# A change to a kernel

A Trainium2 kernel in raw Bass. Each change is traced through the code before it is run; then its result is given, and at the end why.

## The inputs

From the reference program:

~~~python
D_MODEL = 1024
BATCH = 1
SEQ = 512
DEPTH = 1
DEC_BATCH = 8
DEC_SEQ = 1
PAST_LEN = 2048
PAGE_SIZE = 128
N_Q_HEADS = 8
N_KV_HEADS = 2
Q_PER_KV = N_Q_HEADS // N_KV_HEADS
HEAD_DIM = 64
WINDOW = 128
Q_BLOCK = 128
N_BUCKETS = 32
MAX_DISTANCE = 128
N_DELTA_HEADS = 4
DK = 128
DV = 128
CONV_W = 4
CHUNK = 64
N_KEYS = 128
N_EXPERTS = N_KEYS * N_KEYS
PEER_HEADS = 8
PEER_KEY_DIM = 256
PEER_HALF = PEER_KEY_DIM // 2
PEER_TOPK = 16
PEER_BLOCK = 256
RMS_EPS = 1e-6
N_ADA = 6
ATTN_Q_W = N_Q_HEADS * HEAD_DIM
ATTN_KV_W = N_KV_HEADS * HEAD_DIM
DELTA_QK_W = N_DELTA_HEADS * DK
DELTA_V_W = N_DELTA_HEADS * DV
CONV_DIM = 2 * DELTA_QK_W + DELTA_V_W
IN_WIDTHS = (ATTN_Q_W, ATTN_KV_W, ATTN_KV_W, CONV_DIM, N_DELTA_HEADS, N_DELTA_HEADS, DELTA_V_W, D_MODEL, D_MODEL)
IN_W = sum(IN_WIDTHS)
kernel_name = 'hybrid_swa_gdn_peer_step'
~~~

The reference program's inputs, by name, type and shape:

~~~text
x_prompt: float32 [1, 512, 1024]
x_sample: float32 [8, 1, 1024]
cache_swa_k: float32 [1, 8, 128, 2, 64]
cache_swa_v: float32 [1, 8, 128, 2, 64]
state_conv: float32 [1, 8, 3, 1536]
state_delta: float32 [1, 8, 4, 128, 128]
c_prompt: float32 [1, 1024]
c_sample: float32 [8, 1024]
rel_bias: float32 [32, 8]
w_ada: float32 [1, 1024, 6144]
b_ada: float32 [1, 6144]
g_pre_mix: float32 [1, 1024]
g_post_mix: float32 [1, 1024]
g_pre_ffn: float32 [1, 1024]
g_post_ffn: float32 [1, 1024]
w_in: float32 [1, 1024, 4872]
attn_sinks: float32 [1, 8]
w_conv: float32 [1, 4, 1536]
a_log: float32 [1, 4]
dt_bias: float32 [1, 4]
delta_norm: float32 [1, 128]
w_att_out: float32 [1, 512, 1024]
w_delta_out: float32 [1, 512, 1024]
w_out: float32 [1, 1024, 1024]
w_query: float32 [1, 1024, 2048]
sub_keys: float32 [1, 2, 128, 128]
expert_u: float32 [1, 16384, 1024]
expert_v: float32 [1, 16384, 1024]
~~~

## The kernel

This version passes the check below. Parts that the changes do not touch are left out, as marked.

~~~python
from contextlib import ExitStack
from collections import namedtuple
import numpy as np
import concourse.bass as bass
from concourse import mybir
ALU = mybir.AluOpType
ACT = mybir.ActivationFunctionType
AX = mybir.AxisListType
F32 = mybir.dt.float32
U32 = mybir.dt.uint32
P = 128
D = 1024
KT = D // P
SEQ = 512
NT = SEQ // P
NB = 8
HQ, HD = 8, 64
HG = 4
DH = 4
CT_N = 12
WIN = 128
NAT_W = 264
PH = 8
TOPK = 16
NKEY = 128
SLOTS = 7
NQ = 4
EPS = 1e-6
NEG = -1e30
C_ID, C_LE, C_GT, C_ONE, C_LVL, C_IOTA, C_P8, C_8P, C_E4 = 0, 128, 256, 384, 512, 1408, 1424, 1432, 1560
C_W = 1592
K_CONV, K_DN, K_SINK, K_ALOG, K_DT, K_SINKS = 0, 48, 49, 57, 61, 65
K_W = 66
NCOND = 1 + NB
CHUNK = 4
ADA, CONV, QRY_IN, ZED, GATES, BRANCH, QUERY = 0, 48, 60, 64, 68, 84, 92
B_ADA1 = 16
BEHIND, AHEAD = [1] * CT_N + [2] * 4, [1, 2] * DH
def stream_order():
    later = iter(range(B_ADA1, 48))
    order = list(range(B_ADA1))
    for i in range(16):
        order += [CONV + i] + [next(later) for _ in range(BEHIND[i])]
    for m in range(2 * DH):
        order += [next(later) for _ in range(AHEAD[m])] + [ZED + m]
    order += list(range(GATES + 4, BRANCH + 8))
# ... lines 47 to 53 stand in the diff
def loads(n):
    return PLACE[:n + 1].count(PLACE[n])
UNITS = [(t, h) for t in range(NT - 1) for h in range(PH)] + [(NT, 0)] + [(NT - 1, h) for h in range(PH)]
TICKS = [(u, t, h, k) for u, (t, h) in enumerate(UNITS) for k in range(8 if t < NT else 4)]
# ... lines 58 to 64 left out
        return TICKS[i - behind][1]
    return None
# ... lines 67 to 78 stand in the diff
    def __call__(self, ins, sem=None):
        sem = self.own if sem is None else sem
# ... lines 81 to 84 left out
    def __init__(self, eng, banks, full, free, before=0):
        self.eng, self.banks, self.full, self.free, self.n, self.before = eng, banks, full, free, before, before
# ... lines 87 to 96 left out
class Paced:
    def __init__(self, work):
        self.work, self.n = work, 0
    def until(self, n):
        while self.n < n:
            next(self.work)
            self.n += 1
    def finish(self):
        for _ in self.work:
            raise ValueError("more segments than are counted")
def build(nc, I, O):
    with ExitStack() as ctx:
# ... lines 109 to 112 left out
        consts = sb("consts", [P, C_W])
# ... lines 114 to 121 left out
        delta = sb("delta", [P, 512])
# ... lines 123 to 125 left out
        def at(lo, *shape):
            v = arena[:, lo:lo + int(np.prod(shape))]
            if len(shape) == 2:
                v = v.rearrange("p (a b) -> p a b", b=shape[1])
            if len(shape) == 3:
                v = v.rearrange("p (a b c) -> p a b c", b=shape[1], c=shape[2])
            return v
        RING0, REP0, SC0, EG0, HIT0, LANE0 = 0, 14336, 18432, 22528, 23552, 24576
        XA0, HA0, G20 = 25856, 27904, 29952
        HT0, CT0, QT0, Z0, NAT0, KK0, W0, R0 = 30976, 33088, 36256, 37312, 38368, 39160, 39416, 43512
        ring = [at(RING0 + 2 * D * i, 2 * D) for i in range(SLOTS)]
# ... lines 137 to 149 left out
        S = at(LANE0 + 664, 2, NQ, 32)
# ... lines 151 to 154 left out
        x_a, h2_a = at(XA0, 2, D), at(HA0, 2, D)
        x_b, h2_b = at(HT0, 3, D), at(HT0 + 3 * D, 3, D)
        t1 = h2_a[:, 0, :]
        def x_of(t):
            return x_a[:, t, :] if t < 2 else x_b[:, t - 2, :]
        def h2_of(t):
            return h2_a[:, t, :] if t < 2 else h2_b[:, t - 2, :]
        wplace = [at(D * i, D) for i in range(4)] + [at(20992, D)] + [at(W0 + D * i, D) for i in range(4)]
# ... lines 163 to 173 stand in the diff
        zT_ = [at(Z0, DH, w) for w in WIDE]
        gaT_ = [at(16384, KT, WIDE[0]), at(R0, KT, WIDE[1])]
        gbT_ = [at(18496, KT, WIDE[0]), at(R0 + 2112, KT, WIDE[1])]
        odT_ = [at(CT0 + 8 * w, DH, w) for w in WIDE]
        nat, kT = at(NAT0, 3, NAT_W), at(KK0, 2 * P)
# ... lines 179 to 195 stand in the diff
        h2sb, s_g2, scs = at(W0, D), at(W0 + D, D), at(W0 + 2 * D, 2, NKEY)
        def sm(lo, n):
            return small[:, lo:lo + n]
        ssx, rstd, eps, eps128 = sm(0, 8), sm(8, 8), sm(16, 1), sm(17, 1)
# ... lines 200 to 211 left out
        bank = [ctx.enter_context(nc.psum_tensor(f"bank{i}", [P, 512], F32)) for i in range(4)]
        fbank = [ctx.enter_context(nc.psum_tensor(f"fbank{i}", [P, 512], F32)) for i in range(2)]
# ... lines 214 to 220 stand in the diff
            rstd_ready xn_ready hT_ready conv_in conv_out silu_out nat_ready qT_ready kT_ready gx_ready beta_ready g_ready
            sq_ready rn_ready l2_done z_ready nm_ready exp_done prob_ready probT_ready att_done ex_ready mg_ready E_ready
            lm_ready a2_ready wt_ready S_ready r_ready vn_ready qs_ready o_ready orms_ready on_ready od_done gates_ready merged_ready
            mx_ready ms_ready mr_ready h2_ready h2T_ready qry_ready sc_ready""".split()
        s = namedtuple("Semaphores", names)(*(sem(n) for n in names))
        counted = dict(wout_in=32, ss_ready=2, rms_ready=2, rstd_ready=2,
# ... lines 227 to 230 left out
                       merged_ready=8, mx_ready=4, ms_ready=4, mr_ready=4, h2_ready=2, h2T_ready=1, qry_ready=16, sc_ready=8)
        Counts = namedtuple("Counts", list(counted))
        BEFORE = [Counts(*[0] * len(counted)), Counts(**counted)]
        w_full = [sem(f"w_full{i}") for i in range(9)]
        ring_in = [sem(f"ring_in{i}") for i in range(SLOTS)]
        ring_used = [sem(f"ring_used{i}") for i in range(SLOTS)]
        dbanks, abanks = [bank[0:2] + fsum, bank[0:2]], [bank[2:4], bank[2:4]]
        def rows(i):
            return slice(0, P if i < 2 else NB)
        def span(i):
            return slice(i * P, i * P + (P if i < 2 else NB))
        block = ctx.enter_context(nc.Block())
        @block.gpsimd
        def _(pool):
            def row(lo, n):
                return bass.AP(tensor=I["rows"].tensor, offset=lo, ap=[[0, NCOND], [1, n]])
            pool.dma_start(cT[:, :, :], I["cT"]).then_inc(s.cT_in, 16)
            pool.dma_start(xin[:, 0:2, :], I["x"][0:2 * P, :].rearrange("(t p) d -> p t d", p=P)).then_inc(s.x_in, 16)
            pool.dma_start(consts[:, :], I["consts"]).then_inc(s.consts_in, 16)
            pool.dma_start(brow1, row(0, 2 * D)).then_inc(s.rows_in, 16)
            pool.dma_start(grow, row(6 * D, 4 * D)).then_inc(s.rows_in, 16)
            pool.dma_start(onehot[:, :], I["onehot"]).then_inc(s.consts_in, 16)
            pool.dma_start(cols[:, :], I["cols"]).then_inc(s.cols_in, 16)
            pool.dma_start(relx[0:32, :], I["rel"]).then_inc(s.cols_in, 16)
            pool.dma_start(brow2, row(2 * D, 4 * D)).then_inc(s.brow_in, 16)
            pool.dma_start(skt[:, :, :], I["skt"]).then_inc(s.skt_in, 16)
            pool.dma_start(x_a, I["x"][0:2 * P, :].rearrange("(t p) d -> p t d", p=P)).then_inc(s.xr_in, 16)
            for cache, win in (("kc", "ks"), ("vc", "vs")):
                pool.dma_start(O[win][:, 0:WIN - 1, :], I[cache][:, 1:WIN, :]).then_inc(s.win_out, 16)
            pool.wait_ge(s.hT_ready, 4)
            pool.dma_start(wnat, I["wnat"]).then_inc(s.wnat_in, 16)
# ... lines 262 to 268 stand in the diff
            pool.dma_start(I["mod"], mrow2).then_inc(s.mod_out, 16)
            pool.wait_ge(s.mod_out, 16)
            pool.dma_start(v_g2, bass.AP(tensor=I["mod"].tensor, offset=3 * D, ap=[[0, P], [1, D]])).then_inc(s.g2_in, 16)
            pool.wait_ge(s.od_done, 2)
            for i, v in enumerate((v_g1, v_s2, v_a2)):
                pool.dma_start(v, bass.AP(tensor=I["mod"].tensor, offset=i * D, ap=[[0, P], [1, D]])).then_inc(s.mod_in, 16)
            pool.wait_ge(s.h2_ready, 2)
            n = 0
            for i, (u, t, h, k) in enumerate(TICKS):
# ... lines 278 to 286 left out
                for j in (2 * (k % 2), 2 * (k % 2) + 1):
                    if n >= SLOTS:
                        pool.wait_ge(ring_used[n % SLOTS], n // SLOTS)
                    c = 4 * j + k // 2 if t < NT else 4 * (k // 2) + j
                    pool.indirect_dma_start(ring[n % SLOTS], None, I["euv"],
                                            bass.IndirectOffsetOnAxis(cur[:, u % 2, c:c + 1], 0)).then_inc(ring_in[n % SLOTS], 16)
                    n += 1
        @block.scalar
        def _(act):
# ... lines 296 to 304 left out
            def group(g):
                N, W, n_parts = BEFORE[g], WIDE[g], PARTS[g]
                hT, ct, qT, zT, gaT, gbT, h2T, qry = hT_[g], ct_[g], qT_[g], zT_[g], gaT_[g], gbT_[g], h2T_[g], qry_[g]
                attT = qT
                aring = Ring(act, abanks[g], s.aring_full, s.aring_free, aring_n[0])
                def empty(dst, cols_from=slice(0, 512), rows_=slice(0, P), func=ACT.Copy, **kw):
                    b = aring.to_read()
                    src = b[rows_, cols_from]
                    if len(dst.shape) == 3:
                        src = src.rearrange("p (a q) -> p a q", q=dst.shape[2])
                    step(A(dst, src, func, **kw), s.aring_free)
                gate_at = [0]
# ... lines 317 to 323 stand in the diff
                for i in range(n_parts):
                    step(A(rstd[rows(i), i:i + 1], ssx[rows(i), i:i + 1], ACT.Sqrt, bias=eps[rows(i), :], scale=1.0 / D), s.rms_ready)
# ... lines 326 to 333 left out
                for m in range(CT_N):
# ... lines 335 to 341 left out
                    if g:
                        if m == 0:
                            act.wait_ge(s.cst_in, 16)
# ... lines 345 to 351 left out
                act.wait_ge(s.conv_out, N.conv_out + CT_N)
# ... lines 353 to 376 left out
                gt_, gt2, be = gtmp[:, 0:n_parts, :], gtmp2[:, 0:n_parts, :], beta[:, 0:n_parts, :]
# ... lines 378 to 382 left out
                for m in range(2 * DH):
                    if m >= 2:
                        act.wait_ge(s.l2_done, N.l2_done + m - 1)
                    empty(rnb_[g][:, m % 2, :], slice(0, W), func=ACT.Sqrt,
                          bias=eps128 if m < DH else eps, scale=float(P) if m < DH else 1.0)
# ... lines 388 to 397 left out
                for i in range(2):
# ... lines 399 to 404 left out
                    act.wait_ge(s.nm_ready, N.nm_ready + i + 1)
# ... lines 406 to 408 left out
                    for h in range(4, HQ):
                        step(A(prob[:, h, lo:256], prob[:, h, lo:256], ACT.Exp, bias=nm8[:, h:h + 1], accum_out=sm8[:, h:h + 1]))
# ... lines 411 to 416 stand in the diff
                        if half:
                            act.sem_inc(s.probT_ready, 1)
# ... lines 419 to 425 left out
                else:
                    for f in range(2):
                        empty(probT[:, 4 * f:4 * f + 4, :])
                    act.sem_inc(s.kTs_ready, 1)
# ... lines 430 to 433 left out
                    act.wait_ge(s.nm_ready, N.nm_ready + 3)
# ... lines 435 to 480 left out
                if g:
# ... lines 482 to 485 left out
                    act.sem_inc(s.sa_ready, 1)
                    yield
                    yield
                    empty(sdv[2], slice(0, 32), func=ACT.Sqrt, bias=eps, scale=1.0 / P)
                    act.sem_inc(s.sa_ready, 1)
# ... lines 491 to 499 stand in the diff
                    act.sem_inc(s.gates_ready, 2)
                    yield
                else:
                    act.sem_inc(s.gates_ready, 2)
# ... lines 504 to 511 stand in the diff
                    i = k // 2
                    step(A(rstd[rows(i), i:i + 1], ssx[rows(i), i:i + 1], ACT.Sqrt, bias=eps[rows(i), :], scale=1.0 / D), s.mr_ready)
                if g == 0:
# ... lines 515 to 526 left out
                    yield
# ... lines 528 to 534 stand in the diff
                    for i in range(3):
# ... lines 536 to 550 left out
                def scores(quarter):
                    for t in range(2 - g):
                        if g:
                            act.wait_ge(s.eg_ready, unit_of(0, PH - 1) + 1)
                        empty(sc[t][:, quarter * 512:(quarter + 1) * 512])
                        act.sem_inc(s.sc_ready, 1)
                act.wait_ge(s.h2_ready, N.h2_ready + n_parts)
# ... lines 558 to 600 left out
            work = Paced(front())
# ... lines 602 to 607 left out
            for i, (u, t, h, k) in enumerate(TICKS):
# ... lines 609 to 612 left out
                if t == 2 and k == 5 and h < 4:
                    act.wait_ge(s.eg_ready, unit_of(1, PH - 1) + 1)
# ... lines 615 to 618 left out
                for j in (2 * (k % 2), 2 * (k % 2) + 1):
# ... lines 620 to 622 left out
                    if q >= 2:
                        act.wait_ge(ring_used[(n - 8) % SLOTS], (n - 8) // SLOTS + 1)
                    if t < NT:
                        c0, wide = 32 * (NQ * j + k // 2), 32
                    else:
                        c0, wide = NB * (NQ * (k // 2) + j), NB
                    A(S[:, q % 2, j, 0:wide], E4g[:, u % 2, c0:c0 + wide], ACT.Copy, scale=gel[:, q % 2, j:j + 1]).then_inc(s.diag_ready, 1)
# ... lines 630 to 635 stand in the diff
                    act.wait_ge(ring_used[(n - 1) % SLOTS], (n - 1) // SLOTS + 1)
                    for e in range(2):
                        step(A(t1[r, e * 512:(e + 1) * 512], fsum[e][r, :], ACT.Copy))
# ... lines 639 to 645 stand in the diff
        def _(pe):
# ... lines 647 to 649 left out
            def mm(out, lhsT, rhs, first=True, last=True):
                return pe.matmul(out, lhsT, rhs, start=first, stop=last)
# ... lines 652 to 656 left out
            def block_before_used(ins):
                if stream[0] > 1:
                    ins.then_inc(s.w_used, 1)
# ... lines 660 to 687 left out
            def group(g):
                N, W, n_parts = BEFORE[g], WIDE[g], PARTS[g]
                hT, ct, qT, zT, gaT, gbT, h2T, qry, odT = hT_[g], ct_[g], qT_[g], zT_[g], gaT_[g], gbT_[g], h2T_[g], qry_[g], odT_[g]
# ... lines 691 to 921 left out
                if g:
# ... lines 923 to 935 stand in the diff
                    b = dring.to_fill()
                    mm(b[:, 0:32], ones, sdv[5]).then_inc(s.dring_full, 1)
# ... lines 938 to 942 left out
                    pe.wait_ge(s.sn_ready, 1)
# ... lines 944 to 947 left out
                    pe.wait_ge(s.sn_ready, 2)
                    b = aring.to_fill()
                    mm(b[:, 0:32], ones, sdv[10]).then_inc(s.aring_full, 1)
                    yield
                    yield
                    for h in range(DH):
                        pe.wait_ge(s.vd_ready, h + 1)
                        for e in range(2):
                            b = dring.to_fill()
                            mm(b[:, :], kn8[:, h * P:(h + 1) * P], vd_[h % 2].rearrange("p b d -> p (b d)")[:, e * 512:(e + 1) * 512]).then_inc(s.dring_full, 1)
# ... lines 958 to 964 left out
                for m in range(KT):
# ... lines 966 to 972 left out
                        last.then_inc(s.dring_full, 1)
                    yield
                def mix(i, e):
                    pe.wait_ge(s.merged_ready, N.merged_ready + KT)
# ... lines 977 to 983 stand in the diff
                        for e in range(2):
                            mix(i, e)
                            yield
                    yield
# ... lines 988 to 994 stand in the diff
                    for _ in range(9):
                        yield
                for i in range(2):
                    pe.wait_ge(s.h2_ready, N.h2_ready + i + 1)
# ... lines 999 to 1001 left out
                if g:
                    pe.wait_ge(s.h2_ready, N.h2_ready + 3)
# ... lines 1004 to 1006 left out
                    last.then_inc(s.aring_full, 1)
                    yield
                def scores(quarter):
                    pe.wait_ge(s.qry_ready, N.qry_ready + 4 * quarter + 4)
                    for t in range(2 - g):
# ... lines 1012 to 1015 left out
                        last.then_inc(s.aring_full, 1)
# ... lines 1017 to 1048 left out
            def replicate(t):
                pe.wait_ge(s.h2_ready, t + 1)
# ... lines 1051 to 1057 left out
            work = Paced(front())
            work.until(SEGS_BEFORE)
            select(0)
            replicate(0)
            n = 0
# ... lines 1063 to 1083 stand in the diff
                    pe.wait_ge(s.qry_ready, 4 * PH)
                    b = fring.to_fill()
# ... lines 1086 to 1094 left out
        def _(sp):
            N = BEFORE[1]
            def load(n):
                if PLACE[n] in PLACE[:n]:
                    sp.wait_ge(s.w_used, n - PLACE[:n][::-1].index(PLACE[n]))
                sp.dma_start(wplace[PLACE[n]], I["wstream"][STREAM[n]]).then_inc(w_full[PLACE[n]], 16)
            for n in range(N_FIRST):
                if n == N_EARLY - 8:
                    sp.wait_ge(s.mod_out, 16)
                    for e in range(2):
                        sp.dma_start(wout[0][e], I["wout"][:, :, e * 512:(e + 1) * 512]).then_inc(s.wout_in, 16)
                if n == N_EARLY:
# ... lines 1107 to 1121 stand in the diff
            sp.dma_start(O["convp"], carry[:, :, :]).then_inc(s.small_out, 16)
            sp.wait_ge(s.conv_s, 2)
            sp.dma_start(O["convs"], cso).then_inc(s.small_out, 16)
            sp.wait_ge(s.nat_ready, N.nat_ready + 3)
            for c0, win, last in ((0, "ks", "kp"), (P, "vs", "vp")):
# ... lines 1127 to 1178 stand in the diff
            step = Steps(dve, s.dve_step)
            TT, TS, STT, TTR = dve.tensor_tensor, dve.tensor_scalar, dve.scalar_tensor_tensor, dve.tensor_tensor_reduce
# ... lines 1181 to 1215 left out
            def group(g):
                N, W, n_parts = BEFORE[g], WIDE[g], PARTS[g]
                hT, ct, qT, zT, gaT, gbT, odT = hT_[g], ct_[g], qT_[g], zT_[g], gaT_[g], gbT_[g], odT_[g]
# ... lines 1219 to 1262 left out
                    yield
                if g:
# ... lines 1265 to 1271 stand in the diff
                        if i < 3:
                            step(TT(cs, cs, tmp, ALU.add))
# ... lines 1274 to 1431 left out
                for ch in range(2):
                    cs = slice(4 * ch, 4 * ch + 4)
# ... lines 1434 to 1453 left out
                normed(1)
                yield
# ... lines 1456 to 1462 stand in the diff
                        if n == 0:
                            step(made)
# ... lines 1465 to 1469 left out
                    dve.wait_ge(s.sa_ready, 1)
# ... lines 1471 to 1486 left out
                    dve.wait_ge(s.sa_ready, 2)
                    step(recip(rr, rr))
                    step(TT(oo, oo, rr, ALU.mult))
                    step(STT(odT[:, :, 2 * P:W], three(oo, NB), cols[:, K_DN:K_DN + 1], zT[:, :, 2 * P:W], ALU.mult, ALU.mult), s.od_done)
                    yield
                    def state(h):
# ... lines 1493 to 1511 stand in the diff
                        yield
                dve.wait_ge(s.gates_ready, N.gates_ready + 2)
# ... lines 1514 to 1520 left out
                def square_part(src, r, i):
                    step(TTR(junk2[r, :], src, src, 1.0, 0.0, ALU.mult, ALU.add, ssx[r, i:i + 1]), s.ms_ready)
# ... lines 1523 to 1543 stand in the diff
                    yield
# ... lines 1545 to 1553 left out
                    yield
# ... lines 1555 to 1561 stand in the diff
                        yield
# ... lines 1563 to 1640 left out
            def gate_pattern(u):
                dve.wait_ge(s.egs_ready, u + 1)
                if u >= 2:
                    dve.wait_ge(s.diag_ready, 2 * [x[0] for x in TICKS].index(u - 1))
                if UNITS[u][0] < NT:
                    g_ = egs[:, u % 2, :].rearrange("p (j e k) -> p j e k", e=2, k=4)[:, :, 1, :]
                    TT(E4g[:, u % 2, :].rearrange("p (j k m) -> p j k m", k=4, m=32), bc(g_, 3, 32),
                       bc(bc(consts[:, C_E4:C_E4 + 32], 1, 4), 1, 4), ALU.mult).then_inc(s.E4g_ready, 1)
                else:
                    TT(E4g[:, u % 2, 0:64].rearrange("p (k m) -> p k m", m=NB), bc(egs[:, u % 2, 8:16], 2, NB),
                       bc(consts[:, C_P8:C_P8 + NB], 1, 8), ALU.mult).then_inc(s.E4g_ready, 1)
            def square_sum(t):
                r = slice(0, P if t < NT else NB)
                dve.wait_ge(s.f_out, ORDER.index(t) + 1)
                TTR(t2[r, :], t1[r, :], t1[r, :], 1.0, 0.0, ALU.mult, ALU.add, ssx[r, 7:8]).then_inc(s.fs_ready, 1)
                dve.wait_ge(s.fs_ready, ORDER.index(t) + 1)
# ... lines 1657 to 1663 stand in the diff
                dve.wait_ge(s.fr_ready, ORDER.index(t) + 1)
                step(recip(rstd[r, 7:8], rstd[r, 7:8]))
                step(STT(t1[r, :], t1[r, :], rstd[r, 7:8], g2[r, :], ALU.mult, ALU.mult))
                TT(x_of(t)[r, :], x_of(t)[r, :], t1[r, :], ALU.add).then_inc(s.y_ready, 1)
            work = Paced(front())
# ... lines 1669 to 1674 left out
            for i, (u, t, h, k) in enumerate(TICKS):
                if t == NT and k == 0:
                    dve.wait_ge(s.h2sb_ready, 1)
                for j in (2 * (k % 2), 2 * (k % 2) + 1):
                    if t < NT and h == 0 and k < 2:
                        dve.wait_ge(s.rep_ready, 8 * t + 2 * j + 2)
                    if n >= 2 * NQ:
                        dve.wait_ge(s.gelu_done, n - 2 * NQ + 1)
                    dve.wait_ge(ring_in[n % SLOTS], 16 * (n // SLOTS + 1))
                    uh = ring[n % SLOTS][:, 0:D]
                    TTR(uh, uh, rep[j] if t < NT else h2sb, 1.0, 0.0, ALU.mult, ALU.add,
                        dot[:, n // NQ % 2, j:j + 1]).then_inc(s.dots_done, 1)
# ... lines 1687 to 1700 left out
def layout(a):
# ... lines 1702 to 1705 left out
    pair = [h * HD + i for g in range(HG) for h in (g, g + HG) for i in range(HD)]
# ... lines 1707 to 1751 left out
def kernel(**inputs):
# ... lines 1753 to 1757 left out
    ins = {k: nc.dram_tensor("in_" + k, v.shape, F32, kind="ExternalInput").ap() for k, v in arrays.items()}
    ins["skew"] = nc.dram_tensor("skew", (HQ, P, 384), F32, kind="Internal").ap()
    ins["mod"] = nc.dram_tensor("mod", (NCOND, 4 * D), F32, kind="Internal").ap()
# ... lines 1761 to 1771 left out
~~~

## The check

Each version is built for the chip and then run in the instruction-level simulator with its race detector on. The run must end, and the outputs must be finite and agree with the reference within bounds. A version can fail by a data race, a semaphore race, a deadlock, NaN or inf, wrong values, a read of memory that it has not written, or a refusal by the build. The simulator fills memory that was never written with NaN and refuses most reads of bytes that still belong to an earlier tile.

## Change 1, to the kernel above

~~~diff
--- before.py
+++ after.py
@@ -47,7 +47,7 @@
     early = len(order)
     order += list(range(QUERY, QUERY + 16))
     first = len(order)
-    order += list(range(CONV, QUERY + 16))
+    order += list(range(CONV, GATES)) + list(range(GATES + 8, BRANCH)) + list(range(GATES, GATES + 8)) + list(range(BRANCH, QUERY + 16))
     return order, early, first
 STREAM, N_EARLY, N_FIRST = stream_order()
 PLACE = [n % 5 if n < N_EARLY else 5 + (n - N_EARLY) % 4 for n in range(len(STREAM))]
@@ -67,12 +67,18 @@
 def unit_of(t, h):
     return UNITS.index((t, h))
 SEGS_BEFORE = 110
-SEGS_ALL = 281
-PACE = 1.55
+PACE = 110
+WEIGHTS = ([9] * 8 + [10, 4, 8] + [5] * 5 + [9] * 12 + [8, 8] + [9] * 7 + [4, 4, 8] + [11] * 4 + [8] * 4 + [4]
+           + [7, 7, 10, 7, 12, 6, 6, 10] * 2 + [6] * 7 + [4, 7, 7, 6, 13, 13, 5, 13] + [8, 14] * 6
+           + [8, 6, 14, 10, 8, 14, 5, 6] + [8] * 4 + [10] * 5 + [9] * 16 + [8] + [9] * 8
+           + [9] * 12 + [5, 12, 9] * 3 + [7] * 3 + [9] * 16 + [5] + [6, 6])
+WOVEN = 110
 def due(i):
-    if i < 0:
-        return SEGS_BEFORE
-    return min(SEGS_ALL, SEGS_BEFORE + int((i + 1) * PACE))
+    reach = sum(WEIGHTS) * min(1, (i + 1) / WOVEN)
+    n = 0
+    while n < len(WEIGHTS) and sum(WEIGHTS[:n + 1]) <= reach + 1e-6:
+        n += 1
+    return SEGS_BEFORE + n
 class Steps:
     def __init__(self, eng, own):
         self.eng, self.own, self.n = eng, own, {}
@@ -163,11 +169,12 @@
         mrow1, brow1 = at(16384, 2 * D)[0:NCOND], at(18432, 2 * D)[0:NCOND]
         brow2, grow, mrow2 = at(4096, 4 * D)[0:NCOND], at(8192, 4 * D)[0:NCOND], at(12288, 4 * D)[0:NCOND]
         bext = at(20608, 384)[0:HQ]
-        wout = [[at(4096, KT, 512), at(8192, KT, 512)], [at(W0, KT, 512), at(W0, KT, 512)]]
+        MIX_W = [512, 256]
+        wout = [[at(4096, KT, 512), at(8192, KT, 512)], [at(W0 + 2048 * (e % 2), KT, 256) for e in range(4)]]
         WIDE = [2 * P, 2 * P + NB]
         PARTS = [2, 3]
-        xin = at(R0, 3, D)
-        junk, junk2 = at(Z0, D), at(R0, D)
+        xin = at(CT0, 3, D)
+        junk, junk2 = at(HT0, D), at(R0, D)
         hT_ = [at(HT0, KT, w) for w in WIDE]
         ct_ = [at(CT0, CT_N, w) for w in WIDE]
         qT_ = [at(QT0, 4, w) for w in WIDE]
@@ -179,17 +186,19 @@
         wnat = at(R0 + 3072, KT, NAT_W)
         ubuf = at(R0 + 5184, 2, 3 + 2 * P)
         us = at(R0 + 5702, CT_N, NB, 4)
-        cso = at(R0 + 1056, CT_N * NB, 3)
-        sqb_, rnb_ = [at(R0, 2, w) for w in WIDE], [at(R0 + 528, 2, w) for w in WIDE]
+        cso = at(R0 + 5184, CT_N * NB, 3)
+        sqb_, rnb_ = [at(R0 + 4096, 2, w) for w in WIDE], [at(R0 + 4096 + 528, 2, w) for w in WIDE]
         bias, prob, probT = at(R0, HQ, 256), at(R0 + 2048, HQ, 256), at(R0 + 4096, 2 * HQ, P)
-        keyc, valc = at(R0, NB, P), at(R0 + 1024, NB, P)
-        kdec, vb, ATc, Lc, Wc, Tc = (at(R0 + 1024 * i, 2, 512) for i in range(6))
-        mgt = at(R0 + 4096, 2, 512)
+        keyc, valc = at(W0, NB, P), at(W0 + 1024, NB, P)
+        kdec, vb, ATc, Wc, Lc, Tc = (at(R0 + 1024 * i, 2, 512) for i in range(6))
+        mgt = at(R0 + 3072, 2, 512)
         Lm, A2, E1, E2 = (at(W0 + 1024 * i, 2, 512) for i in range(4))
-        sdel = at(R0, DH, NB, P)
-        vd_ = [at(R0 + 4096 + 1024 * i, NB, P)[0:NB] for i in range(2)]
-        kn8, vn8 = at(W0, 512)[0:NB], at(W0 + 512, 512)[0:NB]
-        sdv = [at(W0 + 1024 + 32 * i, 32) for i in range(13)]
+        sdel = [at(R0 + 4096, 2, NB, P), at(R0, 2, NB, P)]
+        vd_ = [at(R0 + 2048 + 1024 * i, NB, P)[0:NB] for i in range(2)]
+        kn8, vn8 = at(NAT0, 512)[0:NB], at(NAT0 + 512, 512)[0:NB]
+        sdv = [consts[:, C_LVL + 32 * i:C_LVL + 32 * i + 32] for i in range(13)]
+        sgx = consts[:, C_LVL + 96:C_LVL + 160]
+        s_g1, s_a2, s_s2 = x_a[0:NB, 0, :], h2_a[0:NB, 1, :], at(R0 + 1024, D)[0:NB]
         v_g1, v_a2, v_s2 = (at(R0 + 2112 + D * i, D) for i in range(3))
         h2T_ = [at(Z0, KT, WIDE[0]), at(Z0 - 8, KT, WIDE[1])]
         qry_ = [at(R0, 2 * PH, w) for w in WIDE]
@@ -214,7 +223,7 @@
         fsum = [ctx.enter_context(nc.psum_tensor(f"fsum{i}", [P, 512], F32)) for i in range(2)]
         names = """fring_full fring_free w_used consts_in cols_in cT_in skt_in rows_in brow_in mrow_ready mrows_ready
             mod_out g2_in silu_c rels_ready ext_ready ext_out kvc_ready us_ready cst_in conv_s win_out row_out keyc_in valc_in
-            sdel_in kTs_ready lt_ready sg_ready sa_ready sp_ready sn_ready vd_ready sd_ready sg2_in small_out delta_out
+            sdel_in kTs_ready lt_ready sg_ready sa_ready sp_ready sn_ready vd_ready sd_ready sg2_in small_out delta_out delta_out_b sdel_in_b
             sc3_ready scs_ready best_ready gexp_ready eg_ready egs_ready cur_ready E4g_ready rep_ready h2sb_ready
             dots_done gelu_done diag_ready f_out fs_ready fr_ready y_ready out_y dve_step act_step
             dring_full dring_free aring_full aring_free x_in x_in_b xr_in xr_in_b wnat_in wnat_in_b bias_in bias_in_b wout_in mod_in mod_in_b ss_ready rms_ready
@@ -262,7 +271,6 @@
             pool.wait_ge(s.ext_ready, 1)
             pool.dma_start(I["skew"], bext.unsqueeze(1).to_broadcast([HQ, P, 384])).then_inc(s.ext_out, 16)
             pool.wait_ge(s.ext_out, 16)
-            pool.wait_ge(s.l2_done, 2 * DH)
             pool.dma_start(bias, bass.AP(tensor=I["skew"].tensor, offset=P - 1,
                                          ap=[[383, P], [P * 384, HQ], [1, 256]])).then_inc(s.bias_in, 16)
             pool.wait_ge(s.mrows_ready, 8)
@@ -317,7 +325,7 @@
                 def gates(n):
                     for m in range(gate_at[0], gate_at[0] + n):
                         dst = gaT[:, m, :] if m < KT else gbT[:, m - KT, :]
-                        empty(dst, slice(0, W), func=ACT.Sigmoid if g == 0 else ACT.Copy)
+                        empty(dst, slice(0, W), func=ACT.Sigmoid)
                     gate_at[0] += n
                 yield
                 act.wait_ge(s.ss_ready, N.ss_ready + n_parts)
@@ -411,6 +419,8 @@
                     step(A(es8, es8, ACT.Exp), s.exp_done)
                     yield
                     fills = 2 if lo else 4
+                    if g and i == 0:
+                        act.wait_ge(s.small_out, 64)
                     for half in range(2):
                         for f in range(half * fills // 2, (half + 1) * fills // 2):
                             empty(probT[:, 4 * f:4 * f + 4, :])
@@ -491,9 +501,13 @@
                     yield
                     for _ in range(5):
                         yield
-                    act.wait_ge(s.delta_out, 32)
-                    for m in range(2 * KT):
-                        gates(1)
+                    act.wait_ge(s.delta_out, 16)
+                    for m in range(KT):
+                        empty(gbT[:, m, :], slice(0, W))
+                        yield
+                    act.wait_ge(s.delta_out_b, 16)
+                    for m in range(KT):
+                        empty(gaT[:, m, :], slice(0, W))
                         yield
                     for v in (gaT, gbT):
                         step(A(v, v, ACT.Sigmoid))
@@ -504,8 +518,9 @@
                 for m in range(KT):
                     yield
                 def mixed(i, e):
-                    dst = (h2_a if g == 0 else h2_b)[rows(i), i, e * 512:(e + 1) * 512]
-                    empty(dst, rows_=rows(i))
+                    w = MIX_W[g]
+                    dst = (h2_a if g == 0 else h2_b)[rows(i), i, e * w:(e + 1) * w]
+                    empty(dst, slice(0, w), rows(i))
                     act.sem_inc(s.mx_ready, 1)
                 def root(k):
                     act.wait_ge(s.ms_ready, N.ms_ready + k + 1)
@@ -528,7 +543,7 @@
                     root(3)
                     yield
                 else:
-                    for e in range(2):
+                    for e in range(4):
                         for i in range(3):
                             mixed(i, e)
                             yield
@@ -630,6 +645,7 @@
                     n += 1
                 if ended(i, 2) is not None:
                     root_f(ended(i, 2))
+                work.until(due(i - 1))
                 if last_tick(i):
                     r = slice(0, P if t < NT else NB)
                     act.wait_ge(s.y_ready, ORDER.index(t))
@@ -639,7 +655,6 @@
                     act.sem_inc(s.f_out, 1)
                     if t < NT - 1:
                         replicate()
-                work.until(due(i - 1))
             work.finish()
             root_f(NT - 1)
         @block.tensor
@@ -923,13 +938,13 @@
                     yield
                     pe.wait_ge(s.sg_ready, 1)
                     b = aring.to_fill()
-                    mm(b[:, 0:64], consts[0:NB, C_ONE:C_ONE + P], at(W0 + 1024 + 96, 64)[0:NB, :]).then_inc(s.aring_full, 1)
-                    pe.wait_ge(s.sdel_in, 16)
+                    mm(b[:, 0:64], consts[0:NB, C_ONE:C_ONE + P], sgx[0:NB, :]).then_inc(s.aring_full, 1)
                     b = dring.to_fill()
                     for h in range(DH):
+                        pe.wait_ge((s.sdel_in, s.sdel_in_b)[h // 2], 16)
                         for q in range(NB):
                             c0 = 2 * (h * NB + q)
-                            last = mm(b[:, c0:c0 + 2], sdel[:, h, q, :], ct[:, h:h + DH + 1:DH, 2 * P + q])
+                            last = mm(b[:, c0:c0 + 2], sdel[h // 2][:, h % 2, q, :], ct[:, h:h + DH + 1:DH, 2 * P + q])
                     last.then_inc(s.dring_full, 1)
                     yield
                     pe.wait_ge(s.sp_ready, 1)
@@ -977,7 +992,7 @@
                     pe.wait_ge(s.wout_in, N.wout_in + 16 * (e + 1))
                     b = aring.to_fill()
                     for k in range(KT):
-                        last = mm(b[rows(i), :], gaT[:, k, span(i)], wout[g][e][:, k, :], k == 0, k == KT - 1)
+                        last = mm(b[rows(i), 0:MIX_W[g]], gaT[:, k, span(i)], wout[g][e][:, k, :], k == 0, k == KT - 1)
                     last.then_inc(s.aring_full, 1)
                 if g == 0:
                     for i in range(2):
@@ -988,7 +1003,7 @@
                     yield
                     yield
                 else:
-                    for e in range(2):
+                    for e in range(4):
                         for i in range(3):
                             mix(i, e)
                             yield
@@ -1063,21 +1078,23 @@
             for i, (u, t, h, k) in enumerate(TICKS):
                 if first_tick(i) and i:
                     pe.wait_ge(s.f_out, ORDER.index(t))
-                pair = [(n + e, (2 * (k % 2) + e)) for e in range(2)]
-                for e in range(2):
-                    for n_, j in pair:
-                        if e == 0:
-                            pe.wait_ge(s.diag_ready, n_ + 1)
-                        v = ring[n_ % SLOTS][:, D + 512 * e:D + 512 * e + 512]
-                        if t < NT:
-                            last = pe.matmul(fsum[e][32 * j:32 * j + 32, :], S[:, n_ // NQ % 2, j, :], v,
-                                             start=h == 0 and k < 2, stop=h == PH - 1 and k >= 6, skip_group_check=True)
-                        else:
-                            last = pe.matmul(fsum[e][0:NB, :], S[:, n_ // NQ % 2, j, 0:NB], v,
-                                             start=k == 0 and j == 0, stop=k == 3 and j == NQ - 1, skip_group_check=True)
-                        if e == 1:
-                            last.then_inc(ring_used[n_ % SLOTS], 1)
                 n += 2
+                group_ = 4 if t < 2 else 2
+                if n % group_ == 0:
+                    for e in range(2):
+                        for n_ in range(n - group_, n):
+                            j = n_ % NQ
+                            if e == 0:
+                                pe.wait_ge(s.diag_ready, n_ + 1)
+                            v = ring[n_ % SLOTS][:, D + 512 * e:D + 512 * e + 512]
+                            if t < NT:
+                                last = pe.matmul(fsum[e][32 * j:32 * j + 32, :], S[:, n_ // NQ % 2, j, :], v,
+                                                 start=h == 0 and k < 2, stop=h == PH - 1 and k >= 6, skip_group_check=True)
+                            else:
+                                last = pe.matmul(fsum[e][0:NB, :], S[:, n_ // NQ % 2, j, 0:NB], v,
+                                                 start=k == 0 and j == 0, stop=k == 3 and j == NQ - 1, skip_group_check=True)
+                            if e == 1:
+                                last.then_inc(ring_used[n_ % SLOTS], 1)
                 if k == 0 and u + 1 < len(UNITS):
                     select(u + 1)
                 if t == 2 and k == 4 and h < 4:
@@ -1107,15 +1124,18 @@
                     sp.wait_ge(s.od_done, 2)
                 load(n)
             n = N_FIRST
-            sp.wait_ge(s.sc_ready, 8)
+            sp.wait_ge(s.merged_ready, KT)
             sp.dma_start(xin[:, 0:2, :], I["x"][2 * P:SEQ, :].rearrange("(t p) d -> p t d", p=P)).then_inc(s.x_in_b, 16)
             sp.dma_start(xin[0:NB, 2, :], I["xs"]).then_inc(s.x_in_b, 16)
-            for _ in range(4):
+            sp.dma_start(us, I["cst"]).then_inc(s.cst_in, 16)
+            for _ in range(3):
                 load(n)
                 n += 1
-            sp.dma_start(us, I["cst"]).then_inc(s.cst_in, 16)
+            sp.wait_ge(s.sc_ready, 8)
             sp.dma_start(wnat, I["wnat"]).then_inc(s.wnat_in_b, 16)
-            for _ in range(CT_N + 8 - 4):
+            sp.dma_start(bias, bass.AP(tensor=I["skew"].tensor, offset=P - 1,
+                                       ap=[[383, P], [P * 384, HQ], [1, 256]])).then_inc(s.bias_in_b, 16)
+            for _ in range(CT_N + 8 - 3):
                 load(n)
                 n += 1
             sp.wait_ge(s.conv_in, N.conv_in + CT_N)
@@ -1127,52 +1147,73 @@
                 sp.dma_start(O[win][:, WIN - 1, :], nat[0:NB, 2, c0:c0 + P]).then_inc(s.row_out, 16)
                 sp.dma_start(O[last], nat[:, 1, c0:c0 + P]).then_inc(s.small_out, 16)
             sp.wait_ge(s.win_out, 32)
-            sp.wait_ge(s.small_out, 64)
-            sp.wait_ge(s.l2_done, N.l2_done + 2 * DH)
-            sp.dma_start(bias, bass.AP(tensor=I["skew"].tensor, offset=P - 1,
-                                       ap=[[383, P], [P * 384, HQ], [1, 256]])).then_inc(s.bias_in_b, 16)
             sp.wait_ge(s.row_out, 32)
-            sp.wait_ge(s.nm_ready, N.nm_ready + 2)
+            sp.wait_ge(s.w_used, n - 2)
             sp.dma_start(keyc, O["ks"].rearrange("b w c -> w b c")).then_inc(s.keyc_in, 16)
             sp.dma_start(valc, O["vs"].rearrange("b w c -> w b c")).then_inc(s.valc_in, 16)
+            sp.wait_ge(s.wt_ready, N.wt_ready + 14)
+            sp.dma_start(sdel[0], I["sdel"][:, 0:2, :, :]).then_inc(s.sdel_in, 16)
+            for _ in range(2):
+                load(n)
+                n += 1
             sp.wait_ge(s.S_ready, N.S_ready + 3)
-            sp.dma_start(O["deltap"], delta[:, :]).then_inc(s.delta_out, 16)
+            sp.dma_start(sdel[1], I["sdel"][:, 2:4, :, :]).then_inc(s.sdel_in_b, 16)
+            sp.dma_start(O["deltap"], delta[:, :]).then_inc(s.small_out, 16)
             sp.wait_ge(s.od_done, N.od_done + 2)
-            sp.dma_start(sdel, I["sdel"]).then_inc(s.sdel_in, 16)
+            load(n)
+            n += 1
             sp.wait_ge(s.sd_ready, 1)
-            sp.dma_start(O["deltas"], sdel).then_inc(s.delta_out, 16)
-            for _ in range(2 * KT + KT):
+            sp.dma_start(O["deltas"][:, 0:2, :, :], sdel[0]).then_inc(s.delta_out, 16)
+            sp.wait_ge(s.sd_ready, 2)
+            sp.dma_start(O["deltas"][:, 2:4, :, :], sdel[1]).then_inc(s.delta_out_b, 16)
+            for _ in range(2 * KT + KT - 3):
                 if n == N_FIRST + CT_N + 8 + 2 * KT + 4:
                     sp.wait_ge(s.gates_ready, N.gates_ready + 2)
                     sp.dma_start(x_b[:, 0:2, :], I["x"][2 * P:SEQ, :].rearrange("(t p) d -> p t d", p=P)).then_inc(s.xr_in_b, 16)
                     sp.dma_start(x_b[0:NB, 2, :], I["xs"]).then_inc(s.xr_in_b, 16)
                 load(n)
                 n += 1
+            def quarter(e):
+                sp.dma_start(wout[1][e], I["wout"][:, :, e * 256:(e + 1) * 256]).then_inc(s.wout_in, 16)
+            sp.wait_ge(s.w_used, n - 2)
+            quarter(0)
             sp.wait_ge(s.merged_ready, N.merged_ready + KT)
-            sp.dma_start(wout[1][0], I["wout"][:, :, 0:512]).then_inc(s.wout_in, 16)
+            quarter(1)
             for i, v in enumerate((v_g1, v_s2, v_a2)):
                 sp.dma_start(v, bass.AP(tensor=I["mod"].tensor, offset=i * D, ap=[[0, P], [1, D]])).then_inc(s.mod_in_b, 16)
             sp.wait_ge(s.mx_ready, N.mx_ready + 3)
-            sp.dma_start(wout[1][1], I["wout"][:, :, 512:D]).then_inc(s.wout_in, 16)
+            quarter(2)
+            sp.wait_ge(s.rep_ready, 16)
+            sp.dma_start(s_a2, I["mod"][1:NCOND, 2 * D:3 * D]).then_inc(s.sg2_in, 16)
+            sp.wait_ge(s.y_ready, 1)
+            sp.dma_start(O["yp"][0:P, :], x_of(0)).then_inc(s.out_y, 16)
             sp.wait_ge(s.mx_ready, N.mx_ready + 6)
-            for _ in range(3):
-                load(n)
-                n += 1
-            sp.wait_ge(s.h2_ready, N.h2_ready + 2)
-            for i, v in enumerate((v_g1, v_s2, v_a2)):
-                sp.dma_start(v[0:NB, :], I["mod"][1:NCOND, i * D:(i + 1) * D]).then_inc(s.mod_in_b, 16)
+            quarter(3)
+            sp.wait_ge(s.out_y, 16)
+            sp.dma_start(s_g1, I["mod"][1:NCOND, 0:D]).then_inc(s.sg2_in, 16)
+            for some in range(2):
+                sp.wait_ge(s.mx_ready, N.mx_ready + 9 + 3 * some)
+                if some:
+                    sp.dma_start(s_s2, I["mod"][1:NCOND, D:2 * D]).then_inc(s.sg2_in, 16)
+                for _ in range(2 - some):
+                    load(n)
+                    n += 1
             for _ in range(2 * PH - 3):
                 load(n)
                 n += 1
             sp.wait_ge(s.h2sb_ready, 1)
             sp.dma_start(s_g2[0:NB, :], I["mod"][1:NCOND, 3 * D:4 * D]).then_inc(s.sg2_in, 16)
             for i, t in enumerate(ORDER):
+                if t == 0:
+                    continue
                 sp.wait_ge(s.y_ready, i + 1)
                 if t < NT:
                     sp.dma_start(O["yp"][t * P:(t + 1) * P, :], x_of(t)).then_inc(s.out_y, 16)
                 else:
                     sp.dma_start(O["ys"], x_of(t)[0:NB, :]).then_inc(s.out_y, 16)
-            sp.wait_ge(s.delta_out, 32)
+            sp.wait_ge(s.small_out, 80)
+            sp.wait_ge(s.delta_out, 16)
+            sp.wait_ge(s.delta_out_b, 16)
             sp.wait_ge(s.out_y, 16 * (NT + 1))
         @block.vector
         def _(dve):
@@ -1265,7 +1306,7 @@
                     dve.wait_ge(s.cst_in, 16)
                     dve.wait_ge(s.us_ready, 1)
                     taps = cols[:, K_CONV:K_CONV + 4 * CT_N].rearrange("p (m i) -> p m i", i=4)
-                    cs, tmp = ct[:, :, 2 * P:W], junk[:, 0:CT_N * NB].rearrange("p (m b) -> p m b", b=NB)
+                    cs, tmp = ct[:, :, 2 * P:W], at(Z0, CT_N * NB).rearrange("p (m b) -> p m b", b=NB)
                     step(TT(cs, us[:, :, :, 0], bc(taps[:, :, 0], 2, NB), ALU.mult))
                     for i in range(1, 4):
                         step(TT(tmp, us[:, :, :, i], bc(taps[:, :, i], 2, NB), ALU.mult))
@@ -1456,7 +1497,7 @@
                 gated(1)
                 yield
                 if g:
-                    eg, be, rr, sgx, prod, ks_, qq_, vn, oo, oo2 = sdv[0], sdv[1], sdv[2], at(W0 + 1024 + 96, 64), sdv[5], sdv[6], sdv[7], sdv[8], sdv[9], sdv[10]
+                    eg, be, rr, prod, ks_, qq_, vn, oo, oo2 = sdv[0], sdv[1], sdv[2], sdv[5], sdv[6], sdv[7], sdv[8], sdv[9], sdv[10]
                     i8 = consts[0:NB, 0:NB]
                     for n, v in enumerate((gg, beta)):
                         made = TT(three(sgx[0:NB, 32 * n:32 * n + 32], NB), bc(v[0:NB, 2, :], 2, NB), bc(i8, 1, DH), ALU.mult)
@@ -1493,19 +1534,19 @@
                         vd = vd_[h % 2]
                         step(TT(vd, bc(vn8[:, h * P:(h + 1) * P], 1, NB), bc(i8, 2, P), ALU.mult), s.vd_ready)
                         for e in range(2):
-                            st = sdel[:, h, 4 * e:4 * e + 4, :]
+                            st = sdel[h // 2][:, h % 2, 4 * e:4 * e + 4, :]
                             step(TT(st, st, bc(eg[:, h * NB + 4 * e:h * NB + 4 * e + 4], 2, P), ALU.mult))
                     state(0)
                     yield
                     for h in range(DH):
                         for e in range(2):
-                            st = sdel[:, h, 4 * e:4 * e + 4, :]
+                            st = sdel[h // 2][:, h % 2, 4 * e:4 * e + 4, :]
                             b = dring.to_read()
                             made = TT(st, st, three(b[:, :]), ALU.add)
                             step(made, s.dring_free)
                         if h + 1 < DH:
                             state(h + 1)
-                        else:
+                        if h % 2:
                             dve.sem_inc(s.sd_ready, 1)
                         yield
                     for m in range(2 * KT + 1):
@@ -1523,21 +1564,25 @@
                 def normal_part(i):
                     r = rows(i)
                     h = h2[r, i, :]
+                    g1 = v_g1 if i < 2 else s_g1
                     dve.wait_ge(s.mr_ready, N.mr_ready + 2 * i + 1)
                     step(recip(rstd[r, i:i + 1], rstd[r, i:i + 1]))
-                    step(STT(h, h, rstd[r, i:i + 1], v_g1[r, :], ALU.mult, ALU.mult))
+                    step(STT(h, h, rstd[r, i:i + 1], g1[r, :], ALU.mult, ALU.mult))
                     step(TT(x[r, i, :], x[r, i, :], h, ALU.add))
                     square_part(x[r, i, :], r, i)
                 def second_part(i):
                     r = rows(i)
                     h = h2[r, i, :]
+                    a2, s2 = (v_a2, v_s2) if i < 2 else (s_a2, s_s2)
                     dve.wait_ge(s.mr_ready, N.mr_ready + 2 * i + 2)
                     step(recip(rstd[r, i:i + 1], rstd[r, i:i + 1]))
-                    step(STT(h, x[r, i, :], rstd[r, i:i + 1], v_a2[r, :], ALU.mult, ALU.mult))
-                    step(TT(h, h, v_s2[r, :], ALU.add), s.h2_ready)
+                    step(STT(h, x[r, i, :], rstd[r, i:i + 1], a2[r, :], ALU.mult, ALU.mult))
+                    step(TT(h, h, s2[r, :], ALU.add), s.h2_ready)
                 def first_part(i):
-                    dve.wait_ge(s.mx_ready, N.mx_ready + (2 * i + 2 if g == 0 else 6))
-                    dve.wait_ge((s.mod_in, s.mod_in_b)[g], 48 if i < 2 else 96)
+                    dve.wait_ge(s.mx_ready, N.mx_ready + (2 * i + 2 if g == 0 else 12))
+                    dve.wait_ge((s.mod_in, s.mod_in_b)[g], 48)
+                    if i == 2:
+                        dve.wait_ge(s.sg2_in, 48)
                     dve.wait_ge((s.xr_in, s.xr_in_b)[g], 16 * (1 + g))
                     square_part(h2[rows(i), i, :], rows(i), i)
                 if g == 0:
@@ -1555,7 +1600,7 @@
                     second_part(1)
                     yield
                 else:
-                    for _ in range(6):
+                    for _ in range(12):
                         yield
                     for i in range(3):
                         first_part(i)
@@ -1657,7 +1702,7 @@
             def finish(t):
                 r = slice(0, P if t < NT else NB)
                 if t == NT:
-                    dve.wait_ge(s.sg2_in, 16)
+                    dve.wait_ge(s.sg2_in, 64)
                 else:
                     dve.wait_ge(s.g2_in, 16)
                 g2 = v_g2 if t < NT else s_g2
~~~

### Trace

1. Hunks in order.
- `stream_order`: group 1 takes the second eight gate blocks before the first eight.
- Pacing becomes `WEIGHTS`/`WOVEN`.
- `wout[1]` becomes four quarters; `xin` moves to CT0, `junk` to HT0.
- `cso`, `sqb_`, `rnb_`, `keyc`, `valc`, `Wc`/`Lc`, `mgt`, `sdel`, `vd_`, `kn8`, `vn8`, `sdv`, `sgx` move; `s_g1`, `s_a2`, `s_s2` are new.
- Semaphores `delta_out_b`, `sdel_in_b` are added.
- Pool drops the `l2_done` wait before `bias`.
- ACT: `gates` always Sigmoid, a `small_out` 64 wait, split gate waits, 12 mixes, `work.until` before the last-tick block.
- PE: split `sdel`, 12 mixes, groups of four matmuls.
- SP: a reordered stream. DVE: sample operands and waits.

2. Pacing. Does `WEIGHTS` match the segments? Entries: 8+3+5+12+2+7+3+4+4+1 = 49; then 16, 7, 8, 12 give 92; then 8, 4, 5, 16, 1, 8 give 134; then 12, 9, 3, 16, 1, 2 give 177. The old count was 281-110 = 171, and mixes go from 6 to 12 yields on ACT, PE and DVE alike: 177. `due(-1)` has reach 0, so n = 0 and the result is 110. From i = 109 every segment is due. `finish` finds none left.

3. Gates. ACT fills `gbT` first, eight times, then `gaT`; the stream holds GATES+8..BRANCH, then GATES..GATES+8, eight each. `gates(n)` formerly covered all 16 in the replaced loop for group 1, so no other group 1 call can remain, and one Sigmoid per value follows from `A(v, v, ACT.Sigmoid)`.

4. `xin` at CT0 covers 33088..36160, inside group 0's `ct` and `odT` (35136..36160). SP reloads it after `merged_ready` reaches KT; the branch matmuls read `odT` before merging, so that closes. In group 1 the convolution overwrites `xin` only after `hT` is built from it. `junk` at HT0 precedes `hT`: DVE's `hT` follows the normalization, which follows the squares. `junk2` stays at R0, so it does not hit `x_b` at HT0.

5. R0 in group 1. `bias` R0..2048 loads after `sc_ready` 8 (two tiles by four quarters), when group 0's `qry` (R0..4096) is fully read. Could something write there before it is used? `sqb_`, `cso`, `keyc` all left that range. `sqb_`/`rnb_` (R0+4096..5152) now overlap `wnat` (R0+3072..5184). ACT's visible order is convolution, then gate inputs `gt_`, then the l2 roots; the `wnat` matmuls feed the gate inputs. The DVE line writing `sqb_` is left out, so this rests on that order.

6. `cso` at R0+5184 shares `ubuf`, and later `probT` (R0+4096..6144). Its output is one of four DMAs on `small_out`: convp, convs, kp, vp = 64, and ACT waits 64 before the first `probT` of group 1. The fifth increment, `deltap`, is issued by SP only after `S_ready`, which follows attention. The write of `cso` is in left-out lines; it must follow the last use of `ubuf`.

7. `keyc`/`valc` at W0 use places 5 and 6. N_FIRST is at place 5, and after 20 loads n is again at place 5, so blocks n-4, n-3 sit there. `load` itself waits index+1, so block n-3 is free at `w_used` n-2. This agrees. Those four blocks are the z weights, used before attention, so SP cannot stall attention here.

8. `sdel[0]` (R0+4096..6144) covers `Lc` and `Tc`, after `wt_ready` N+14: seven levels (C_LVL spans 896 = 7*128) by two chunks. Does a later step read `Tc`? Those lines are left out; swapping `Wc` and `Lc` leaves `Wc` outside the range, and `mgt` moves onto `Wc` at R0+3072. No printed line reads `Tc` afterward. `sdel[1]` covers `kdec`, `vb`, after `S_ready` N+3, the same point at which the final `delta` is stored. Loads into places 5 and 6 cover `Lm`, `A2`, likewise after the 14th step; place 7 (`E1`) waits `od_done`.

9. State outputs. `gbT` spans R0+2112..4224: it touches `vd_` (R0+2048..4096) and `sdel[0]`. After `delta_out` 16 only heads 0 and 1 are surely done; is `vd_` of head 3 still read? Each `gbT` write reads an aring bank PE fills after all `vd_` matmuls in its program, and the Trainium skill's TensorE page states that matmuls complete in program order. That closes it. `gaT` (R0..2112) waits `delta_out_b`. `sd_ready` rises at h = 1 and h = 3, matching SP's waits of 1 and 2.

10. `sdv` in C_LVL uses 13*32 = 416 of 896 columns, after the level masks' last use; `sgx` at +96 is slots 3 and 4 as before. `kn8`/`vn8` end at NAT0+1024, below W0 = NAT0+1048. `row_out` is awaited by SP before `keyc`, which attention needs.

11. Mix quarters: each is 8*256 = 2048 floats. Quarter 0 waits `w_used` n-2 (places 5, 6), quarter 1 `merged_ready`, quarter 2 `mx_ready` 3, quarter 3 six. Waits 16*(e+1) match. Quarters 0 and 1 may be in flight together on `wout_in`; the DMA page warns that a partial count on a shared semaphore can mislead, so this is a residual doubt. Group 0 issues its two halves on one semaphore with the same intermediate wait, though that alone proves nothing for the chip.

12. Deadlock on SP between quarter 2 and 3: it waits `rep_ready` 16, then `y_ready` 1. Total weight is 1519; the first e = 3 mix is due at 1241, tick 1241/1519*110, about 90. Tile 0 ends at tick 63, its finish a few ticks later. So both waits are met long before PE needs quarter 3. `s_a2` in `h2_a` row 1 follows its replication; `s_g1` in `x_a` row 0 follows `out_y` 16. `s_s2` (R0+1024) follows all 12 mixes, clear of `junk2` R0..1024 and of `v_g1` at R0+2112. `sg2_in` is 48, then 64.

13. Later loads: places 5 and 6 after `mx_ready` 9, place 7 after 12; 2+1+13 = 16 query blocks. `yp` and `ys` outputs: one early, four in the loop, total 16*(NT+1).

14. PE groups of four: n reaches a multiple of 4 at odd k, so each tile ends flushed, and 128 slots precede t = 2's smaller groups on a boundary. Pool has seven slots, so four gathers fit without a release; ACT's `S` needs slot n-8 only, already retired. ACT's earlier `work.until(due(i-1))` asks for segments PE has already been due before this tick. No cycle appears.

15. Weighing. No printed line shows a certain fault. The riskiest access is `sdel[0]` over `Tc`, closed by `sp.wait_ge(s.wt_ready, N.wt_ready + 14)` only if `Tc` is dead there; second come `sqb_` over `wnat` and the shared `wout_in`. A data race would be the likeliest failure. The forecast is a pass.

Verdict before the run: it passes the check (chance of passing: 69 in 100).

### Result

The version failed with a semaphore race.

~~~text
SemaphoreRace: PE (I-10021) waits for semaphore $171 wout_in >= 48, which can be met by SP (I-12241) (incremented it to 48) and also by SP (I-12243) (incremented it to 64): on hardware the wait may pass after either.
~~~

## Trying a fix

Step 11 found it: `quarter(0)` gives `wout_in` 48 and `quarter(1)` 64, both in flight at PE's wait for 48. Quarters 1 and 2, then 2 and 3, can overlap likewise. SP must await each predecessor's completion; group 0's jointly issued halves need PE to wait for 32.

~~~diff
--- before.py
+++ after.py
@@ -990,5 +990,5 @@
                 def mix(i, e):
                     pe.wait_ge(s.merged_ready, N.merged_ready + KT)
-                    pe.wait_ge(s.wout_in, N.wout_in + 16 * (e + 1))
+                    pe.wait_ge(s.wout_in, N.wout_in + (16 * (e + 1) if g else 32))
                     b = aring.to_fill()
                     for k in range(KT):
@@ -1175,4 +1175,6 @@
                 n += 1
             def quarter(e):
+                if e:
+                    sp.wait_ge(s.wout_in, N.wout_in + 16 * e)
                 sp.dma_start(wout[1][e], I["wout"][:, :, e * 256:(e + 1) * 256]).then_inc(s.wout_in, 16)
             sp.wait_ge(s.w_used, n - 2)
~~~

SP now waits for 48, 64 and 80 before quarters 1, 2 and 3, so each increment is ordered after those that PE's matching wait counts. The waits name DMAs already issued, so they close no cycle, and no semaphore is added. Group 0 waits for both halves, which SP issues together. What remains is a second fault that this one hid, likely in the moved buffers over left-out lines, such as `sdel[0]` or `sqb_`. Chance of passing: 66 in 100.

The patched version passed the check.

The passing run confirms that the ordered quarters satisfy the check. The patch cures the fault, but adds more order than needed: quarters 0 and 1 can no longer be in flight together, nor can 1 and 2 or 2 and 3, where separate semaphores would keep that overlap. SP's later issues wait too. So "SP must await each predecessor's completion" was too strict. Group 0's wait for 32 was not tested alone, and the kernel before change 1 passed with its wait for 16, so the check does not show that it is needed; the patched version was not run on a chip.

## Why change 1 failed

The deciding rule is that an increment which a wait for at least a count did not count is safe when it is ordered after that wait, or after the increments that the wait counted. An increment ordered after neither races if, as here, the wait can be met by it in place of a counted one. The Trainium skill's DMA page gives the ground: two DMAs in flight on one semaphore can meet a wait before the first has landed, because the engines post separately. Before the change, the second half of group 1 was issued after `N.mx_ready + 3`, which follows PE's first wait.

On a chip. By the DMA page a chip could read an unlanded quarter 0; not run.

The trace in hindsight. Step 11 had the place and let it go: "Quarters 0 and 1 may be in flight together on `wout_in`" was called "a residual doubt". Its "Waits 16*(e+1) match" checked only totals. The lines `quarter(0)`, the `merged_ready` wait and `quarter(1)` settle the doubt, since no completion of quarter 0 lies between. Step 11 also missed quarter 2 against the wait for 64 and quarter 3 against the wait for 80.

Step 14's "128 slots precede t = 2's smaller groups" is a miscount: two tiles of 64 ticks with two slots each make 256, which is still a multiple of four. Step 15's "No printed line shows a certain fault" was false. It then named a data race as likeliest and forecast a pass, ranking the cited warning below `Tc`.

The comparison with group 0 was no excuse, as step 11 itself said. Why the checker accepted its intermediate wait for 16 is not shown. In the patched version PE waits for both halves there.

The other doubts in step 15, `Tc` and `sqb_` over `wnat`, were not faults that the check finds in the patched version, which keeps those lines.

To carry over. When several DMAs count on one semaphore, it is enough for each intermediate wait that every DMA it does not count is issued only after that wait has passed or after all the DMAs it counts have completed. Otherwise the count alone does not name which piece landed.
